# A change to a kernel

A Trainium2 kernel in raw Bass. Each change is traced through the code before it is run; then its result is given, and at the end why.

## The inputs

From the reference program:

~~~python
D_MODEL = 1024
BATCH = 1
SEQ = 256
DEPTH = 2
HEAD_DIM = 64
EPS = 1e-6
A_HEADS = 8
A_PATTERNS = ((128, 1), (512, 4), (2048, 16))
B_Q_HEADS = 8
B_KV_HEADS = 2
B_GROUP = B_Q_HEADS // B_KV_HEADS
B_WINDOW = 128
ATTN_BLOCK = 128
ROPE_THETA = 500000.0
ROT_DIM = HEAD_DIM // 4
C_HEADS = 8
C_KEY_DIM = D_MODEL // C_HEADS
C_VAL_DIM = D_MODEL // C_HEADS
C_CHUNK = 64
D_FF = (7 * D_MODEL) // 2
N_EXPERTS = 8
TOP_K = 2
MOE_BLOCK = 128
N_EVEN = (DEPTH + 1) // 2
N_ODD = DEPTH // 2
A_WIDTH = A_HEADS * HEAD_DIM
B_Q_WIDTH = B_Q_HEADS * HEAD_DIM
B_KV_WIDTH = B_KV_HEADS * HEAD_DIM
IN_ATTN = 3 * A_WIDTH + B_Q_WIDTH + 2 * B_KV_WIDTH
MIX_ATTN = A_WIDTH + B_Q_WIDTH
C_K_WIDTH = C_HEADS * C_KEY_DIM
C_V_WIDTH = C_HEADS * C_VAL_DIM
IN_REC = 2 * C_K_WIDTH + 2 * C_V_WIDTH
kernel_name = "hybrid_dilated_swa_hgrn2_moe"
~~~

The reference program's inputs, by name, type and shape:

~~~text
x: float32 [1, 256, 1024]
positions: int32 [1, 256]
g_mix: float32 [2, 1024]
g_ffn: float32 [2, 1024]
g_final: float32 [1024]
w_in_attn: float32 [1, 1024, 2304]
w_out_attn: float32 [1, 1024, 1024]
attn_sinks: float32 [1, 8]
w_in_rec: float32 [1, 1024, 4096]
rec_lower_bounds: float32 [2, 1024]
rec_norm_g: float32 [1, 1024]
w_out_rec: float32 [1, 1024, 1024]
w_gate_dense: float32 [1, 1024, 3584]
w_up_dense: float32 [1, 1024, 3584]
w_down_dense: float32 [1, 3584, 1024]
w_router: float32 [1, 1024, 8]
w_gate_moe: float32 [1, 8, 1024, 3584]
w_up_moe: float32 [1, 8, 1024, 3584]
w_down_moe: float32 [1, 8, 3584, 1024]
~~~

## The kernel

This version passes the check below. Parts that the changes do not touch are left out, as marked.

~~~python
from contextlib import ExitStack
import numpy as np
import concourse.bass as bass
from concourse import mybir
ALU = mybir.AluOpType
ACT = mybir.ActivationFunctionType
AX = mybir.AxisListType
F32 = mybir.dt.float32
F32R = mybir.dt.float32r
I32 = mybir.dt.int32
U32 = mybir.dt.uint32
U8 = mybir.dt.uint8
P = 128
TT = 2
TOK = P * TT
D = 1024
KC = D // P
EPS = 1e-6
HD = 64
AH, BH, KVH = 8, 8, 2
# ... lines 21 to 25 left out
NE = 8
CAP = 128
HALF = CAP // 2
UNIT = 2048
BLK = 512
RAW = 7
SPL = 3
# ... lines 33 to 38 stand in the diff
BIG = 3.0e38
SCALE = HD ** -0.5
GATE, UP, TR, YB = 0, 2, 4, 6
TB = (4, 5, 2, 3)
# ... lines 43 to 46 left out
OUT_A = ((3, 6), (7, 0))
FILLER = {0: (6, 0, 0, 4), 1: (6, 1, 0, 4), 2: (7, 0, 0, 4), 3: (7, 1, 0, 4), 4: (8, 0, 0, 4), 5: (8, 1, 0, 4),
          8: (9, 0, 0, 2), 9: (9, 1, 0, 2), 11: (9, 0, 2, 4), 12: (9, 1, 2, 4),
          13: (10, 0, 0, 2), 14: (10, 0, 2, 4), 16: (10, 1, 0, 2), 17: (10, 1, 2, 4)}
# ... lines 51 to 63 stand in the diff
EMPTY = 65536
LAST_BLOCK = FIRST_BLOCK[LAST_PLACE]
GU = 4 * FB
DOWN = FCH // 2
# ... lines 68 to 74 left out
class Tally:
    def __init__(self):
        self.count, self.per, self.var, self.rounds = {}, {}, None, 0
    def at(self, key, less=0):
# ... lines 79 to 81 left out
    def step(self, key, by=1):
        self.count[key] = self.count.get(key, 0) + by
        return self.at(key)
    def enter(self, var, per):
        self.var, self.per, self.start = var, per, dict(self.count)
# ... lines 87 to 90 left out
        self.count, self.var = dict(self.start), rounds
def spread(ap, dim, n):
    shape = list(ap.shape)
    assert shape[dim] == 1
    shape[dim] = n
    return ap.broadcast_to(shape)
# ... lines 97 to 99 left out
def build(nc, x, positions, g_mix, g_ffn, g_final, w_in_attn, w_out_attn, attn_sinks, w_in_rec,
# ... lines 101 to 103 left out
    with ctx:
        def sb(name, shape, dt=F32):
            return ctx.enter_context(nc.sbuf_tensor(name, shape, dt))
# ... lines 107 to 109 left out
        w_hi = sb("w_hi", [P, SPL, UNIT], F32R)
        w_lo = sb("w_lo", [P, SPL, UNIT], F32R)
        X = sb("X", [P, TT, D])
        U = sb("U", [P, TT, D])
        t_hi = sb("t_hi", [P, KC, TOK], F32R)
        t_lo = sb("t_lo", [P, KC, TOK], F32R)
        h_hi = sb("h_hi", [P, 2, BLK], F32R)
        h_lo = sb("h_lo", [P, 2, BLK], F32R)
# ... lines 118 to 121 left out
        slots = sb("slots", [P, P])
        iota8 = sb("iota8", [P, 8])
        lev_mask = sb("lev_mask", [P, LEVELS, P], U8)
        col = sb("col", [P, 56])
# ... lines 126 to 130 left out
        ss = sb("ss", [P, 5, 8])
# ... lines 132 to 140 left out
        rt = sb("rt", [P, 12, TT, 8])
# ... lines 142 to 144 left out
        gl = sb("gl", [P, TT])
        ebase = sb("ebase", [P, 8])
        rowf = sb("rowf", [P, 4, TT, 8])
        row_f = sb("row_f", [P, 4, TT, 2])
        row_to = sb("row_to", [P, TT, 2], U32)
        row_from = sb("row_from", [P, TT, 2], U32)
        cnt = sb("cnt", [P, 4])
        kb = sb("kb", [P, NE])
# ... lines 153 to 160 stand in the diff
        slot_f = sb("slot_f", [P, BLOCKS])
        token_at = sb("token_at", [P, LAST_COL + 1], U32)
        slot_at = sb("slot_at", [P, BLOCKS], U32)
        unit_of = sb("unit_of", [P, 1], U32)
        behind_wait = sb("behind_wait", [P, 1], U32)
        token_now = sb("token_now", [P, 1], U32)
        slot_now = sb("slot_now", [P, 1], U32)
        nrounds = sb("nrounds", [P, 2], I32)
        bank = [ctx.enter_context(nc.psum_tensor(f"bank{i}", [P, BLK], F32)) for i in range(8)]
        def w_at(a, n):
            return work[:, a:a + n]
        NH = 2 * AH + BH + 2 * KVH + AH
        proj = w_at(0, TT * NH * HD).rearrange("p (t h d) -> p t h d", t=TT, h=NH)
        qkT = w_at(4608, 13 * TOK).rearrange("p (c n) -> p c n", c=13)
        k_twice = w_at(12544, 2 * TT * P).rearrange("p (t h r d) -> p t h r d", t=TT, h=KVH, r=2)
# ... lines 176 to 195 left out
        ybuf = w_at(4608, D)
        y_hi = [t_lo[:, 4 * m:4 * m + 4, 0:CAP] for m in range(2)]
        y_lo = [t_lo[:, 4 * m:4 * m + 4, CAP:2 * CAP] for m in range(2)]
        beside = w_at(7680, 512).rearrange("p (s c n) -> p s c n", s=2, n=HALF)
# ... lines 200 to 204 left out
        over = w_at(10264, 1)
# ... lines 206 to 211 left out
        SL = w_at(8960, TOK).rearrange("p (t c) -> p t c", t=TT)
        gf = w_at(9216, D)
        gain_row = w_at(5632, D)
# ... lines 215 to 218 left out
        tokens_out = nc.dram_tensor("tokens_out", [TOK + 1, D], F32).ap()
        ids = nc.dram_tensor("ids", [BLOCKS * CAP, 1], F32).ap()
        done = nc.dram_tensor("done", [2 * NE * CAP, D], F32).ap()
# ... lines 222 to 231 left out
        gain_row_in = sem("gain_row_in")
        sinks = sem("sinks")
        loaded = [sem(f"loaded{i}") for i in range(RAW)]
        hi_done, lo_done = sem("hi_done"), sem("lo_done")
        hi_half, lo_half = sem("hi_half"), sem("lo_half")
        unit_done = sem("unit_done")
        full = [sem(f"full{i}") for i in range(8)]
# ... lines 239 to 243 left out
        u_done = sem("u_done")
# ... lines 245 to 252 left out
        roped, keys_twice = sem("roped"), sem("keys_twice")
# ... lines 254 to 268 left out
        last_done = sem("last_done")
        y_half, yh_done, part_sq, bias_set = sem("y_half"), sem("yh_done"), sem("part_sq"), sem("bias_set")
        zero_set, zeroed, shares_set = sem("zero_set"), sem("zeroed"), sem("shares_set")
        rows_set, rows_sent, row_block = sem("rows_set"), sem("rows_sent"), sem("row_block")
        ids_sent, ids_in = sem("ids_sent"), sem("ids_in")
        col_set, slot_set, cleared = sem("col_set"), sem("slot_set"), sem("cleared")
        tab_set, counted = sem("tab_set"), sem("counted")
        beside_done, sum_done, half_stored = sem("beside_done"), sem("sum_done"), sem("half_stored")
        y_stored, y_back = sem("y_stored"), sem("y_back")
        out_done, stored = sem("out_done"), sem("stored")
# ... lines 279 to 301 left out
        FILLS = {GATE: 4, GATE + 1: 3 + 1, UP: 4, UP + 1: 3 + 1, TR: 4, TR + 1: 3, YB: 1, YB + 1: 1}
        FULLS = {GATE + 1: 1, UP + 1: 1, TR: 4, TR + 1: 3}
        ROUND = dict([(f"fill{b}", c) for b, c in FILLS.items()] + [(f"full{b}", c) for b, c in FULLS.items()],
                     unit=FFN_UNITS)
# ... lines 306 to 311 left out
        def _(sp):
# ... lines 313 to 347 left out
            def load_phase(e_down, e_next):
                at = U0 + GU
                for pair in range(2 * FB):
                    load_pair(e_next, pair, at)
                    at += 2
                    if pair >= LAG:
                        load(expert_unit(GU + pair - LAG, e_down), at)
                        at += 1
                for j in range(2 * FB - LAG, DOWN):
                    load(expert_unit(GU + j, e_down), at)
                    at += 1
            for pair in range(2 * FB):
                load_pair(0, pair, U0 + 2 * pair)
            sp.wait_ge(rounds_in, 1)
            e_down = 0
            for place, _ in BEFORE_LOOP[1:]:
# ... lines 364 to 374 stand in the diff
                e_next = sp.value_load(perm[0:1, place:place + 1], min_val=0, max_val=NE - 1)
                load_phase(e_down, e_next)
                e_down = e_next
# ... lines 378 to 380 left out
            for t in range(TT):
                for m, ready in ((1, out_done), (0, out_left)):
                    ms = slice(m * BLK, (m + 1) * BLK)
                    sp.wait_ge(ready, t + 1)
                    sp.dma_start(ov[:, t, ms], outb[:, t, ms]).then_inc(stored, 16)
            sp.wait_ge(stored, 16 * TT * 2)
        @block.gpsimd
        def _(pool):
# ... lines 389 to 394 left out
            pool.affine_select(out=ident[:], in_=ident[:], compare_op=ALU.not_equal, fill=1.0, base=0,
                               pattern=[[-1, P]], channel_multiplier=1).then_inc(consts, 1)
            pool.affine_select(out=tri[:], in_=tri[:], compare_op=ALU.is_gt, fill=0.0, base=0,
                               pattern=[[1, P]], channel_multiplier=-1).then_inc(consts, 1)
# ... lines 399 to 403 left out
            pool.iota(mi[:, 0, P:3 * P], pattern=[[-1, TOK]], base=P, channel_multiplier=1).then_inc(consts, 1)
            pool.iota(mi[:, 1, 0:P], pattern=[[0, P]], base=0, channel_multiplier=1).then_inc(consts, 1)
            pool.iota(mi[:, 1, P:2 * P], pattern=[[1, P]], base=0, channel_multiplier=0).then_inc(consts, 1)
            pool.iota(mi[:, 1, 2 * P:3 * P], pattern=[[1, P]], base=0, channel_multiplier=-1).then_inc(consts, 1)
            pool.memset(mk[:, 0, :], 0.0).then_inc(mk_zero, 1)
            pool.iota(kb[:, 1:NE], pattern=[[-1, NE - 1]], base=-1, channel_multiplier=0,
                      allow_small_or_imprecise_dtypes=True).then_inc(tab_set, 1)
            pool.memset(kb[:, 0:1], 4096.0).then_inc(tab_set, 1)
            for q in range(NE):
                pool.memset(tab[:, 0, q:q + 1], float(FIRST_BLOCK[q] * CAP - 1)).then_inc(tab_set, 1)
            pool.iota(tab[:, 1, 0:SMALL_FROM], pattern=[[CAP, SMALL_FROM]], base=OVER_BLOCK * CAP - CAP - 1,
                      channel_multiplier=0, allow_small_or_imprecise_dtypes=True).then_inc(tab_set, 1)
            pool.iota(tab[:, 1, SMALL_FROM:NE], pattern=[[CAP, NE - SMALL_FROM]],
                      base=(OVER_BLOCK + SMALL_FROM) * CAP - HALF - 1, channel_multiplier=0,
# ... lines 418 to 439 stand in the diff
                      allow_small_or_imprecise_dtypes=True).then_inc(tab_set, 1)
            pool.iota(unit_of[:], pattern=[[0, 1]], base=1, channel_multiplier=0).then_inc(tab_set, 1)
            pool.wait_ge(unit_done, 20)
            pool.memset(zeros, 0.0).then_inc(zero_set, 1)
            pool.memset(empty, float(EMPTY)).then_inc(zero_set, 1)
            pool.wait_ge(zero_set, 2)
            pool.dma_start(tokens_out[TOK:, :], zeros[0:1]).then_inc(zeroed, 16)
            pool.dma_start(ids.rearrange("(r p) o -> r (p o)", p=CAP), empty).then_inc(zeroed, 16)
            for r in (0, *range(2, BLOCKS)):
                pool.dma_start(done[r * CAP:(r + 1) * CAP, :], zeros).then_inc(zeroed, 16)
            pool.wait_ge(zeroed, 16 * ZEROED)
            pool.dma_start(done[CAP:2 * CAP, :], zeros).then_inc(y_stored, 16)
# ... lines 452 to 460 left out
            for j in range(4):
                pool.wait_ge(qp_done, j + 1)
                pair = [w[:, j * BLK:(j + 1) * BLK].rearrange("p (n two) -> p n two", two=2) for w in (qT, kT)]
# ... lines 464 to 478 left out
            def link(ins):
                ins.then_inc(pool_seq, 1)
                seq[0] += 1
                pool.wait_ge(pool_seq, seq[0])
# ... lines 483 to 492 left out
            for r in range(2):
                link(pool.tensor_tensor(rowf[:, 2 + r], rowf[:, 1], rt[:, 6 + r], ALU.mult))
                for half in (4, 2, 1):
                    link(pool.tensor_tensor(rowf[:, 2 + r, :, 0:half], rowf[:, 2 + r, :, 0:half],
                                            rowf[:, 2 + r, :, half:2 * half], ALU.add))
                link(pool.tensor_copy(row_f[:, 0, :, r:r + 1], rowf[:, 2 + r, :, 0:1]))
            pool.tensor_copy(row_to[:], row_f[:, 0]).then_inc(rows_set, 1)
            pool.wait_ge(rows_set, 1)
            for t in range(TT):
# ... lines 502 to 516 stand in the diff
                link(pool.tensor_tensor(in_turn[:, :, 0:half], in_turn[:, :, 0:half], in_turn[:, :, half:2 * half],
# ... lines 518 to 532 stand in the diff
            link(pool.tensor_copy(row_from[:], row_f[:, 2]))
            pool.wait_ge(gate_set, 1)
            for t in range(TT):
                link(pool.tensor_scalar(rt[:, 9, t, :], rt[:, 6, t, :], rt[:, 4, t, 2:3], None, ALU.mult))
                link(pool.tensor_scalar(rt[:, 10, t, :], rt[:, 7, t, :], rt[:, 4, t, 3:4], None, ALU.mult))
            link(pool.tensor_tensor(gates[:, :, 0:NE], rt[:, 9], rt[:, 10], ALU.add))
            pool.wait_ge(rounds_in, 1)
# ... lines 540 to 546 stand in the diff
            done_v = done.rearrange("(r p) d -> p r d", p=CAP)
            done_h = done.rearrange("(r p) d -> p r d", p=HALF)
            pool.wait_ge(free[TR], TR_FREED)
# ... lines 550 to 556 stand in the diff
            pool.wait_ge(cleared, 1)
            pool.wait_ge(slot_set, 1)
            def fetch(col, times):
                at = token_at[:, col:col + 1] if isinstance(col, int) else token_at[:, bass.ds(col, 1)]
                pool.tensor_tensor(token_now[:], at, unit_of[:], ALU.mult).then_inc(col_set, 1)
                pool.wait_ge(col_set, times)
                pool.tensor_tensor(behind_wait[:], unit_of[:], unit_of[:], ALU.mult)
                pool.indirect_dma_start(out=xrow, out_offset=None, in_=tokens_out,
                                        in_offset=bass.IndirectOffsetOnAxis(ap=token_now[:, 0:1], axis=0),
                                        bounds_check=TOK, oob_is_err=False).then_inc(row_block, 16)
            def store_large(col, times):
                at = slot_at[:, col:col + 1] if isinstance(col, int) else slot_at[:, bass.ds(col, 1)]
                pool.tensor_tensor(slot_now[:], at, unit_of[:], ALU.mult).then_inc(slot_set, 1)
                pool.wait_ge(slot_set, times + 1)
                pool.tensor_tensor(behind_wait[:], unit_of[:], unit_of[:], ALU.mult)
                pool.indirect_dma_start(out=done, out_offset=bass.IndirectOffsetOnAxis(ap=slot_now[:, 0:1], axis=0),
                                        in_=ybuf, in_offset=None, bounds_check=BLOCKS * CAP - 1,
                                        oob_is_err=False).then_inc(y_stored, 16)
# ... lines 575 to 587 stand in the diff
            fetch(FIRST_BLOCK[BEFORE_LOOP[2][0]], 2)
# ... lines 589 to 623 stand in the diff
                for r in range(2):
                    pool.indirect_dma_start(out=back[t][r], out_offset=None, in_=done,
                                            in_offset=bass.IndirectOffsetOnAxis(ap=row_from[:, t, r:r + 1], axis=0)
                                            ).then_inc(y_back, 16)
            pool.wait_ge(gf_in, 16)
            for t in range(TT):
                pool.wait_ge(part_sq, t + 1)
                pool.tensor_tensor(outb[:, t, 0:BLK], X[:, t, 0:BLK], gf[:, 0:BLK], ALU.mult).then_inc(prod_done, 1)
        @block.scalar
        def _(act):
            n = Tally()
            def link(ins):
                ins.then_inc(act_seq, 1)
                act.wait_ge(act_seq, n.step("seq"))
            def wait_full(b):
                n.step(f"fill{b}")
                act.wait_ge(full[b], n.step(f"full{b}"))
            def wait_units(k, *banks):
                saw_product(*banks)
# ... lines 643 to 649 stand in the diff
            def drained(*banks):
                for b in banks:
                    act.wait_ge(free[b], n.at(f"fill{b}"))
# ... lines 653 to 715 left out
            def place(nb, b):
                to, src = proj_place(nb, 0, bank[b])
# ... lines 718 to 812 left out
            def hidden_hi(g):
                wait_full(TR + g % 2)
                act.activation(h_hi[:, g % 2, :], bank[TR + g % 2][:], ACT.Copy).then_inc(hh_done, 1)
            def hidden_beside(g):
                wait_full(TR + g % 2)
                both = bank[TR + g % 2][:].rearrange("p (c two n) -> p c two n", two=2, n=HALF)
                act.activation(beside[:, g % 2], both[:, :, 1, :], ACT.Copy).then_inc(beside_done, 1)
            def hidden_hi_small(g):
                act.wait_ge(sum_done, n.step("sum"))
                act.activation(h_pack[:, g % 2, :, 0, :], summed[:, g % 2], ACT.Copy).then_inc(hh_done, 1)
# ... lines 823 to 902 left out
            def hidden(g, small):
                to = start + group_at(g) + SPL
# ... lines 905 to 918 left out
            def phase(small, last=False):
                for w in range(WIDE + 1):
                    if w == 0:
                        hidden(0, small)
                        hidden(1, small)
                    elif w < WIDE:
                        hidden(2 * w, small)
                    gate_rows(w, start + behind_pair(4 * w + 1 if w < WIDE else 4 * w))
                    if w:
                        hidden(2 * w + 1 if w < WIDE else 2 * w, small)
                    if last and w == 1:
                        wait_full(TR)
                        act.activation(ST[:], bank[TR][:, 0:TOK], ACT.Copy).then_inc(free[TR], 1)
# ... lines 932 to 938 stand in the diff
                    gather_hi(t_hi)
                split_to(start + FFN_UNITS + AHEAD)
                results()
            act.activation(epsc[:, 2:3], epsc[:, 0:1], ACT.Silu)
            for w in range(WIDE):
                gate_rows(w, U0 + 8 * w + 4)
                if w == 1:
                    split_to(U0 + 16 + SPL)
                    wait_full(TR)
                    act.activation(token_f[:, 0:LAST_COL], bank[TR][:, 0:LAST_COL], ACT.Copy).then_inc(free[TR], 1)
                    assert n.count[f"fill{TR}"] == TR_FREED
            gate_rows(WIDE, U0 + 8 * WIDE + 2)
            gather_hi(t_lo)
            split_to(start + AHEAD)
            for _, small in BEFORE_LOOP[:-1]:
# ... lines 954 to 974 stand in the diff
            act.activation(y_hi[0], bank[YLAST[0]][:].rearrange("p (c n) -> p c n", c=4), ACT.Copy).then_inc(yh_done, 1)
            act.wait_ge(unit_done, unit_at(start + DOWN))
            act.activation(y_hi[1], bank[YLAST[1]][:].rearrange("p (c n) -> p c n", c=4), ACT.Copy).then_inc(yh_done, 1)
            saw_product(*YLAST)
            def part_square(t, m):
# ... lines 980 to 982 left out
                act.activation(U[:, t, ms], X[:, t, ms], ACT.Square,
                               accum_out=ss[:, 4, 2 * m + t:2 * m + t + 1]).then_inc(part_sq, 1)
# ... lines 985 to 992 left out
            for t in range(TT):
                act.wait_ge(prod_done, t + 1)
                act.wait_ge(inv_done, t + 1)
                act.activation(outb[:, t, 0:BLK], outb[:, t, 0:BLK], ACT.Copy,
                               scale=ss[:, 4, 4 + t:5 + t]).then_inc(out_left, 1)
        @block.vector
        def _(dve):
            n = Tally()
            def link(ins):
                ins.then_inc(dve_seq, 1)
                dve.wait_ge(dve_seq, n.step("seq"))
            def wait_full(b):
                n.step(f"fill{b}")
                dve.wait_ge(full[b], n.step(f"full{b}"))
            def wait_units(k, *banks):
                saw_product(*banks)
# ... lines 1009 to 1015 stand in the diff
            def drained(*banks):
                for b in banks:
                    dve.wait_ge(free[b], n.at(f"fill{b}"))
# ... lines 1019 to 1022 left out
            def split_to(k):
                while n.count.get("half", 0) < 2 * k:
# ... lines 1025 to 1027 left out
                    if at % 2:
                        dve.wait_ge(hi_half, n.step("unit"))
# ... lines 1030 to 1234 left out
            def hidden_lo(g):
                wait_full(TR + g % 2)
                dve.wait_ge(hh_done, n.step("hh"))
                dve.tensor_tensor(h_lo[:, g % 2, :], bank[TR + g % 2][:], h_hi[:, g % 2, :].bitcast(F32),
                                  ALU.subtract).then_inc(free[TR + g % 2], 1)
            def hidden_sum(g):
                wait_full(TR + g % 2)
                dve.wait_ge(beside_done, n.step("beside"))
                both = bank[TR + g % 2][:].rearrange("p (c two n) -> p c two n", two=2, n=HALF)
                dve.tensor_tensor(summed[:, g % 2], both[:, :, 0, :], beside[:, g % 2], ALU.add).then_inc(sum_done, 1)
            def hidden_lo_small(g):
                dve.wait_ge(hh_done, n.step("hh"))
                dve.tensor_tensor(h_pack[:, g % 2, :, 1, :], summed[:, g % 2], h_pack[:, g % 2, :, 0, :].bitcast(F32),
                                  ALU.subtract).then_inc(free[TR + g % 2], 1)
# ... lines 1249 to 1447 left out
            dve.tensor_tensor(mk[:, 1:3, :], R[6], R[7], ALU.add).then_inc(mask_done, 1)
# ... lines 1449 to 1455 left out
            dve.scalar_tensor_tensor(cols[:, :, 0:NE], pos, 1.0, mk[:, 1:3, :], ALU.add, ALU.mult).then_inc(free[4], 1)
            drained(4)
            for t in range(TT):
# ... lines 1459 to 1465 stand in the diff
                                   spread(key.rearrange("p (e o) -> p e o", o=1), 2, NE), ALU.is_gt))
            link(dve.reduce_sum(place_of, ahead, AX.X))
            link(dve.tensor_tensor(is_at, spread(place_of.rearrange("p (e o) -> p e o", o=1), 2, NE),
                                   spread(iota8[:].rearrange("p (o q) -> p o q", o=1), 1, NE), ALU.is_equal))
# ... lines 1470 to 1474 left out
            dve.reduce_max(over[:, 0:1], over8, AX.X).then_inc(counted, 1)
# ... lines 1476 to 1503 left out
            def hidden(g, small):
                to = start + group_at(g) + SPL
# ... lines 1506 to 1512 left out
            def phase(small, last=False):
                for g in range(FB):
                    hidden(g, small)
                    if g % 2 or g == FB - 1:
                        up_rows(g // 2, start + behind_pair(min(2 * g + 1, 2 * FB - 1)))
                    if last and g == 3:
# ... lines 1519 to 1525 stand in the diff
                saw_product(YB, YB + 1)
                n.count["half"] = 2 * (start + AHEAD)
            for w in range(WIDE):
# ... lines 1529 to 1531 left out
            split_to(U0 + 8 * WIDE + 2 + SPL)
            gather_lo(t_lo)
            up_rows(WIDE, U0 + GU)
            for _, small in BEFORE_LOOP[:-1]:
# ... lines 1536 to 1555 stand in the diff
                for t in range(TT):
                    link(dve.scalar_tensor_tensor(X[:, t, :], back[t][r], row_f[:, 3, t, r:r + 1], X[:, t, :],
                                                  ALU.mult, ALU.add))
            dve.wait_ge(last_done, TT + 1)
# ... lines 1560 to 1584 left out
        def _(pe):
# ... lines 1586 to 1594 left out
            def unit():
# ... lines 1596 to 1601 left out
            def triple(o, lh, ll, rh, rl, start, stop):
                pe.matmul(o, lh, rh, start=start, stop=False)
                pe.matmul(o, lh, rl, start=False, stop=False)
                return pe.matmul(o, ll, rh, start=False, stop=stop)
            def pair(o, packed, rh, rl, start, stop):
                pe.matmul(o, packed, rh, start=start, stop=False)
                return pe.matmul(o, packed, rl, start=False, stop=stop)
# ... lines 1609 to 1787 left out
            def down_units(g, tiles, ybanks, groups):
                drained(TR + g % 2)
                per = 4 // tiles
                for u in range(per // 2):
                    s = unit()
                    for c in range(2):
# ... lines 1794 to 1796 left out
                        for t in range(tiles):
                            for m in range(2):
                                hs = slice((cc * tiles + t) * P, (cc * tiles + t + 1) * P)
                                ws = slice(c * D + m * BLK, c * D + (m + 1) * BLK)
# ... lines 1801 to 1804 left out
            def down_unit(j, small=False, into=0, to=(YB, YB + 1)):
                g, u = j // 2, j % 2
                hp = (g + into) % 2
                if u == 0 and (into or g % 2 == 0 or g + 2 >= FB):
                    drained(TR + hp)
                s = unit()
                for c in range(2):
                    if c:
                        unit_rest()
                    hs = slice((u * 2 + c) * P, (u * 2 + c + 1) * P)
                    for m in range(2):
                        ws = slice(c * D + m * BLK, c * D + (m + 1) * BLK)
                        first, fin = j == 0 and c == 0, j == DOWN - 1 and c == 1
                        if small:
                            last = pair(bank[to[m]][:], h_hi[:, hp, hs], w_hi[:, s, ws], w_lo[:, s, ws], first, fin)
                        else:
                            last = triple(bank[to[m]][:], h_hi[:, hp, hs], h_lo[:, hp, hs], w_hi[:, s, ws],
                                          w_lo[:, s, ws], first, fin)
                last.then_inc(unit_done, 1)
            def last_down_unit():
                s = unit()
                for m in range(2):
                    for c in range(2):
                        if m < c:
# ... lines 1829 to 1836 stand in the diff
                for k in kk:
                    at = k - kk[0]
                    if at == len(kk) // 2:
                        unit_rest()
                    for m in range(n_cols // BLK):
                        ws = slice(at * n_cols + m * BLK, at * n_cols + (m + 1) * BLK)
# ... lines 1843 to 1848 left out
                last.then_inc(unit_done, 1)
# ... lines 1850 to 1876 left out
            for m in range(2):
                for c in range(2):
                    if m < c:
                        unit_rest()
                    for t in range(TT):
                        if m == c == t == 1:
                            transposes(X, x_halves, parts=(0, 1), early=2)
                        hs = slice((c * TT + t) * P, (c * TT + t + 1) * P)
                        ws = slice(c * D + m * BLK, c * D + (m + 1) * BLK)
# ... lines 1886 to 2066 left out
            def block_pair(at, rows_t, small):
                if at < 4 * WIDE:
                    to, packed, part, units, banks = (GATE, UP)[at % 4 // 2], small and at % 4 > 1, at % 2, 4, 2
                else:
                    to, packed, part, units, banks = (GATE, UP)[at % 2], small and at % 2 == 1, 0, 2, 1
# ... lines 2072 to 2080 left out
            def phase(small_down, small_next, rows_t, last=False):
                before = n.count["u"]
                for at in range(2 * FB):
                    if at % 4 < 2 and at // 4 * 2 + at % 2 < FB:
                        expert_transposes(at // 4 * 2 + at % 2)
                    block_pair(at, rows_t, small_next)
                    if last and at == 6:
                        pe.wait_ge(last_done, TT)
                        open_bank(TR)
                        for t in range(TT):
                            one_hot = pe.transpose(bank[TR][:, t * P:(t + 1) * P], SL[:, t, :], ident[:])
                        one_hot.then_inc(full[TR], 1)
                    if at == 2 * FB - 1 and not last:
                        row_transposes()
                    if at == LAG:
                        open_bank(YB)
                        open_bank(YB + 1)
                    if at >= LAG:
                        down_unit(at - LAG, small_down)
                for j in range(2 * FB - LAG, DOWN):
                    if last and j == DOWN - 2:
                        drained(UP)
                        expert_transposes(0, into=1)
                    down_unit(j, small_down)
                n.count["u"] = before
            for at in range(2 * FB):
                if at == 8:
# ... lines 2108 to 2113 left out
                    last.then_inc(full[TR], 1)
                block_pair(at, t_hi, False)
                if at == 2 * FB - 2:
                    row_transposes()
# ... lines 2118 to 2137 stand in the diff
            for m in range(2):
                pe.wait_ge(yh_done, m + 1)
                for t in range(TT):
# ... lines 2141 to 2143 left out
                drained(YLAST[m])
                for t in range(TT):
                    pe.matmul(bank[LAST[t][m]][:].rearrange("p (c n) -> p c n", c=4), ST[:, t * P:(t + 1) * P],
                              y_lo[m], start=False, stop=True).then_inc(full[LAST[t][m]], 1)
# ... lines 2148 to 2166 left out
~~~

## The check

Each version is built for the chip and then run in the instruction-level simulator with its race detector on. The run must end, and the outputs must be finite and agree with the reference within bounds. A version can fail by a data race, a semaphore race, a deadlock, NaN or inf, wrong values, a read of memory that it has not written, or a refusal by the build. The simulator fills memory that was never written with NaN and refuses most reads of bytes that still belong to an earlier tile.

## Change 1, to the kernel above

~~~diff
--- before.py
+++ after.py
@@ -33,6 +33,7 @@
 FB = FF // BLK
 FCH = FF // P
 FFN_UNITS = 4 * FB + FCH // 2
+LOOP_UNITS = 2 * FFN_UNITS
 LEAD = RAW + SPL
 AHEAD = 3
 LEVELS = 7
@@ -51,13 +52,13 @@
 SPLIT_AT = {2: 10, 4: 11, 8: 12, 16: 13}
 LAST = ((TR, TR + 1), (GATE, UP))
 YLAST = (GATE + 1, UP + 1)
-SMALL_FROM = 5
-BEFORE_LOOP = ((0, False), (5, True), (1, False))
-LOOP_PLACE = 2
-BEHIND_LOOP = ((6, True), (3, False), (7, True), (4, False))
-LAST_PLACE = 4
-FIRST_BLOCK = (0, 4, 5, 2, 15, 1, 3, 14)
-OVER_BLOCK = 6
+SMALL_FROM = 4
+BEFORE_LOOP = ((0, False), (4, True), (1, False))
+LOOP_SMALL, LOOP_LARGE = 5, 2
+BEHIND_LOOP = ((6, True), (3, False), (7, True))
+LAST_PLACE = 7
+FIRST_BLOCK = (0, 1, 2, 3, 4, 5, 6, 15)
+OVER_BLOCK = 7
 BLOCKS = 2 * NE
 SMALL_COL = BLOCKS
 LAST_COL = 2 * BLOCKS
@@ -153,8 +154,8 @@
         tab = sb("tab", [P, 3, NE])
         perm = sb("perm", [P, NE], I32)
         turn_of = sb("turn_of", [P, NE + 2], I32)
-        half_row = sb("half_row", [P, 2, 14], I32)
-        col_of = sb("col_of", [P, 9], I32)
+        turn_small = sb("turn_small", [P, 1 + NE // 2], I32)
+        block_of = sb("block_of", [P, 17], I32)
         token_id = sb("token_id", [P, TT])
         slot_of = sb("slot_of", [P, BLOCKS])
         token_f = sb("token_f", [P, LAST_COL + 1])
@@ -364,11 +365,12 @@
                 e_next = sp.value_load(perm[0:1, place:place + 1], min_val=0, max_val=NE - 1)
                 load_phase(e_down, e_next)
                 e_down = e_next
-            before = sp.value_load(nrounds[0:1, 0:1], min_val=1, max_val=NE + 1)
+            before = sp.value_load(nrounds[0:1, 0:1], min_val=1, max_val=NE // 2 + 1)
             with sp.Fori(0, before) as i:
-                n.enter(i, {"unit": FFN_UNITS})
-                load_phase(sp.value_load(turn_of[0:1, bass.ds(i, 1)], min_val=0, max_val=NE - 1),
-                           sp.value_load(turn_of[0:1, bass.ds(i + 1, 1)], min_val=0, max_val=NE - 1))
+                n.enter(i, {"unit": LOOP_UNITS})
+                small = sp.value_load(turn_small[0:1, bass.ds(i, 1)], min_val=0, max_val=NE - 1)
+                load_phase(sp.value_load(turn_of[0:1, bass.ds(i, 1)], min_val=0, max_val=NE - 1), small)
+                load_phase(small, sp.value_load(turn_of[0:1, bass.ds(i + 1, 1)], min_val=0, max_val=NE - 1))
                 n.leave(before)
             e_down = sp.value_load(turn_of[0:1, bass.ds(before, 1)], min_val=0, max_val=NE - 1)
             for place, _ in BEHIND_LOOP:
@@ -418,22 +420,14 @@
                       allow_small_or_imprecise_dtypes=True).then_inc(tab_set, 1)
             pool.memset(tab[:, 2, 0:SMALL_FROM], float(CAP)).then_inc(tab_set, 1)
             pool.memset(tab[:, 2, SMALL_FROM:NE], float(HALF)).then_inc(tab_set, 1)
-            for m in range(2):
-                pool.iota(half_row[:, m, 0:8], pattern=[[2, 8]], base=2 * OVER_BLOCK + m,
+            for c, count, step, base in ((0, 2, 1, FIRST_BLOCK[LOOP_LARGE - 1]), (2, 4, 1, OVER_BLOCK),
+                                         (6, 1, 0, 2 * FIRST_BLOCK[LOOP_SMALL] - 1),
+                                         (7, 4, 2, 2 * (OVER_BLOCK + SMALL_FROM) - 1),
+                                         (12, 3, 1, SMALL_COL + OVER_BLOCK + SMALL_FROM + 1),
+                                         (15, 1, 0, SMALL_COL + FIRST_BLOCK[BEHIND_LOOP[0][0]]),
+                                         (16, 1, 0, 2 * FIRST_BLOCK[BEHIND_LOOP[0][0]] - 1)):
+                pool.iota(block_of[:, c:c + count], pattern=[[step, count]], base=base,
                           channel_multiplier=0).then_inc(tab_set, 1)
-                pool.iota(half_row[:, m, 8:9], pattern=[[0, 1]], base=2 * FIRST_BLOCK[BEHIND_LOOP[0][0]],
-                          channel_multiplier=0).then_inc(tab_set, 1)
-                for c, (place, small) in enumerate(BEHIND_LOOP):
-                    pool.iota(half_row[:, m, 9 + c:10 + c], pattern=[[0, 1]],
-                              base=2 * FIRST_BLOCK[place] + (0 if small else m) - 1,
-                              channel_multiplier=0).then_inc(tab_set, 1)
-            pool.wait_ge(roped, 6)
-            for t in range(TT):
-                keys = proj[:, t, 2 * AH + BH:2 * AH + BH + KVH, :].rearrange("p h (r d) -> p h r d", r=1)
-                pool.tensor_copy(k_twice[:, t], spread(keys, 2, 2)).then_inc(keys_twice, 1)
-            pool.iota(col_of[:, 0:8], pattern=[[1, 8]], base=OVER_BLOCK, channel_multiplier=0).then_inc(tab_set, 1)
-            pool.iota(col_of[:, 8:9], pattern=[[0, 1]], base=SMALL_COL + FIRST_BLOCK[BEHIND_LOOP[0][0]],
-                      channel_multiplier=0).then_inc(tab_set, 1)
             pool.iota(token_id[:], pattern=[[P, TT]], base=0, channel_multiplier=1,
                       allow_small_or_imprecise_dtypes=True).then_inc(tab_set, 1)
             pool.iota(slot_of[:], pattern=[[CAP, BLOCKS]], base=0, channel_multiplier=1,
@@ -502,15 +496,6 @@
                 for r in range(2):
                     pool.indirect_dma_start(out=ids, out_offset=bass.IndirectOffsetOnAxis(ap=row_to[:, t, r:r + 1], axis=0),
                                             in_=token_id[:, t:t + 1], in_offset=None).then_inc(ids_sent, 16)
-            pool.wait_ge(gain_row_in, 16)
-            for t in range(TT):
-                pool.tensor_scalar(U[:, t, :], X[:, t, :], ss[:, 3, 4 + t:5 + t], None, ALU.mult).then_inc(u_done, 1)
-            for t in range(TT):
-                pool.wait_ge(u_done, TT + t)
-                pool.tensor_tensor(U[:, t, :], U[:, t, :], gain_row, ALU.mult).then_inc(u_done, 1)
-            pool.wait_ge(u_done, 2 * TT)
-            for t in range(TT):
-                pool.dma_start(tokens_out[t * P:(t + 1) * P, :], U[:, t, :]).then_inc(rows_sent, 16)
             link(pool.tensor_tensor(in_turn, is_at.rearrange("p e q -> p q e"),
                                     spread(iota8[:].rearrange("p (o e) -> p o e", o=1), 1, NE), ALU.mult))
             for half in (4, 2, 1):
@@ -518,15 +503,27 @@
                                         ALU.add))
             turn = in_turn[:, :, 0]
             link(pool.tensor_copy(perm[:], turn))
-            link(pool.tensor_copy(turn_of[:, 0:2], turn[:, LOOP_PLACE - 1:LOOP_PLACE + 1]))
-            link(pool.tensor_copy(turn_of[:, 2:NE + 2], turn))
-            link(pool.tensor_scalar(nrounds[:, 0:1], over[:, 0:1], float(NE), 1.0, ALU.mult, ALU.add))
+            link(pool.tensor_copy(turn_of[:, 0:2], turn[:, LOOP_LARGE - 1:LOOP_LARGE + 1]))
+            link(pool.tensor_copy(turn_of[:, 2:2 + SMALL_FROM], turn[:, 0:SMALL_FROM]))
+            link(pool.tensor_copy(turn_small[:, 0:1], turn[:, LOOP_SMALL:LOOP_SMALL + 1]))
+            link(pool.tensor_copy(turn_small[:, 1:], turn[:, SMALL_FROM:]))
+            link(pool.tensor_scalar(nrounds[:, 0:1], over[:, 0:1], float(NE // 2), 1.0, ALU.mult, ALU.add))
             behind = SMALL_COL + FIRST_BLOCK[BEHIND_LOOP[0][0]]
-            link(pool.tensor_scalar(col_of[:, 0:1], over[:, 0:1], float(OVER_BLOCK - behind), float(behind), ALU.mult,
+            first_over = SMALL_COL + OVER_BLOCK + SMALL_FROM
+            link(pool.tensor_scalar(block_of[:, 11:12], over[:, 0:1], float(first_over - behind), float(behind), ALU.mult,
                                     ALU.add))
             pool.tensor_copy(nrounds[:, 1:2], nrounds[:, 0:1]).then_inc(rounds_in, 1)
             pool.wait_ge(ids_sent, 16 * 2 * TT)
             pool.dma_start(by_block[:], ids.rearrange("(r p) o -> r (p o)", p=CAP)).then_inc(ids_in, 16)
+            pool.wait_ge(gain_row_in, 16)
+            for t in range(TT):
+                pool.tensor_scalar(U[:, t, :], X[:, t, :], ss[:, 3, 4 + t:5 + t], None, ALU.mult).then_inc(u_done, 1)
+            for t in range(TT):
+                pool.wait_ge(u_done, TT + t)
+                pool.tensor_tensor(U[:, t, :], U[:, t, :], gain_row, ALU.mult).then_inc(u_done, 1)
+            pool.wait_ge(u_done, 2 * TT)
+            for t in range(TT):
+                pool.dma_start(tokens_out[t * P:(t + 1) * P, :], U[:, t, :]).then_inc(rows_sent, 16)
             pool.memset(xrow, 0.0).then_inc(cleared, 1)
             link(pool.tensor_scalar(row_f[:, 1], row_f[:, 0], LAST_BLOCK * CAP - 0.5, None, ALU.is_lt))
             link(pool.tensor_tensor(row_f[:, 2], row_f[:, 0], row_f[:, 1], ALU.mult))
@@ -540,7 +537,9 @@
             e_last = pool.value_load(perm[0:1, LAST_PLACE:LAST_PLACE + 1], min_val=0, max_val=NE - 1)
             link(pool.tensor_copy(gl[:].rearrange("p (t o) -> p t o", o=1), cols[:, :, bass.ds(e_last, 1)]))
             for t in range(TT):
-                pool.tensor_scalar(SL[:, t, :], slots[:], gl[:, t:t + 1], None, ALU.is_equal).then_inc(last_done, 1)
+                pool.tensor_scalar(SL[:, t, :].rearrange("p (r n) -> p r n", r=2),
+                                   spread(slots[:, 0:HALF].rearrange("p (r n) -> p r n", r=1), 1, 2), gl[:, t:t + 1],
+                                   None, ALU.is_equal).then_inc(last_done, 1)
             pool.wait_ge(last_done, TT)
             pool.tensor_copy(gl[:].rearrange("p (t o) -> p t o", o=1),
                              gates[:, :, bass.ds(e_last, 1)]).then_inc(last_done, 1)
@@ -550,7 +549,7 @@
             link(pool.tensor_scalar(slot_f[:], token_f[:, 0:BLOCKS], TOK - 0.5, float(EMPTY), ALU.is_gt, ALU.mult))
             link(pool.tensor_tensor(slot_f[:], slot_f[:], slot_of[:], ALU.add))
             pool.tensor_copy(slot_at[:], slot_f[:]).then_inc(slot_set, 1)
-            link(pool.tensor_scalar(token_f[:, LAST_COL:LAST_COL + 1], token_f[:, LAST_BLOCK:LAST_BLOCK + 1], float(TOK),
+            link(pool.tensor_scalar(token_f[:, LAST_COL:LAST_COL + 1], token_f[:, SMALL_COL + LAST_BLOCK:SMALL_COL + LAST_BLOCK + 1], float(TOK),
                                     None, ALU.min))
             link(pool.tensor_copy(token_at[:], token_f[:]))
             pool.wait_ge(rows_sent, 16 * TT)
@@ -575,13 +574,14 @@
             def results_ready(rounds):
                 pool.wait_ge(free[YB], Y_FREED[0] + 1 + rounds)
                 pool.wait_ge(free[YB + 1], Y_FREED[1] + 1 + rounds)
-            def store_small(half_block, halves_before):
-                pool.dma_start(done_h[:, bass.ds(half_block, 1), :], ybuf[0:HALF]).then_inc(half_stored, 16)
+            def store_small(less, halves_before):
+                pool.dma_start(done_h[:, bass.ds(less + 1, 1), :], ybuf[0:HALF]).then_inc(half_stored, 16)
                 pool.wait_ge(half_stored, 16 * halves_before + 16)
-                pool.dma_start(done_h[:, bass.ds(half_block, 1), :], ybuf[HALF:CAP],
+                pool.tensor_tensor(behind_wait[:], unit_of[:], unit_of[:], ALU.mult)
+                pool.dma_start(done_h[:, bass.ds(less + 1, 1), :], ybuf[HALF:CAP],
                                accum_op=ALU.add).then_inc(y_stored, 16)
-            def half_block(m, c):
-                return pool.value_load(half_row[0:1, m, c:c + 1], min_val=0, max_val=4 * NE - 2)
+            def block_at(c, most):
+                return pool.value_load(block_of[0:1, bass.ds(c, 1)], min_val=0, max_val=most)
             rounds_past = U0 + GU + 2 * FB * 2 + 2 * FB - LAG
             fetch(SMALL_COL + FIRST_BLOCK[BEFORE_LOOP[1][0]], 1)
             pool.wait_ge(unit_done, U0 + GU - 1)
@@ -589,35 +589,37 @@
             results_ready(0)
             store_large(FIRST_BLOCK[BEFORE_LOOP[0][0]], 1)
             pool.wait_ge(unit_done, rounds_past)
-            fetch(FIRST_BLOCK[LOOP_PLACE], 3)
+            fetch(SMALL_COL + FIRST_BLOCK[LOOP_SMALL], 3)
             results_ready(1)
-            store_small(2 * FIRST_BLOCK[BEFORE_LOOP[1][0]], 0)
-            before = pool.value_load(nrounds[0:1, 0:1], min_val=1, max_val=NE + 1)
-            ahead_of = [half_block(0, 9 + c) for c in range(4)]
+            store_small(2 * FIRST_BLOCK[BEFORE_LOOP[1][0]] - 1, 0)
+            before = pool.value_load(nrounds[0:1, 0:1], min_val=1, max_val=NE // 2 + 1)
+            behind_large = block_at(before, BLOCKS - 1)
+            behind_small = pool.value_load(block_of[0:1, 16:17], min_val=0, max_val=2 * BLOCKS - 2)
             with pool.Fori(0, before) as i:
-                pool.wait_ge(unit_done, i * FFN_UNITS + (rounds_past + FFN_UNITS))
-                col = pool.value_load(col_of[0:1, bass.ds(i, 1)], min_val=0, max_val=LAST_COL)
-                fetch(col, i + 4)
-                results_ready(i + 2)
-                store_large(i + FIRST_BLOCK[LOOP_PLACE - 1], i + 2)
-            for q in range(4):
+                pool.wait_ge(unit_done, i * LOOP_UNITS + (rounds_past + FFN_UNITS))
+                large, next_large = block_at(i, BLOCKS - 1), block_at(i + 1, BLOCKS - 1)
+                fetch(next_large, i * 2 + 4)
+                results_ready(i * 2 + 2)
+                store_large(large, i + 2)
+                pool.wait_ge(unit_done, i * LOOP_UNITS + (rounds_past + 2 * FFN_UNITS))
+                next_small, small = block_at(i + 11, LAST_COL), block_at(i + 6, 2 * BLOCKS - 2)
+                fetch(next_small, i * 2 + 5)
+                results_ready(i * 2 + 3)
+                store_small(small, i + 1)
+            for q in range(3):
                 past = rounds_past + FFN_UNITS * (1 + q)
-                if q < 3:
-                    pool.wait_ge(unit_done, before * FFN_UNITS + past)
-                    place, small = BEHIND_LOOP[q + 1]
-                    fetch(SMALL_COL + FIRST_BLOCK[place] if small else LAST_COL if place == LAST_PLACE else FIRST_BLOCK[place],
-                          before + (4 + q))
-                results_ready(before + (2 + q))
+                if q < 2:
+                    pool.wait_ge(unit_done, before * LOOP_UNITS + past)
+                    fetch(LAST_COL if q else FIRST_BLOCK[BEHIND_LOOP[1][0]], before * 2 + (4 + q))
+                results_ready(before * 2 + (2 + q))
                 if q == 0:
-                    store_large(before + FIRST_BLOCK[LOOP_PLACE - 1], before + 2)
-                elif q == 2:
+                    store_large(behind_large, before + 2)
+                elif q == 1:
+                    store_small(behind_small, before + 1)
+                else:
+                    pool.tensor_tensor(row_f[:, 3, 0], row_f[:, 1, 0], rt[:, 4, 0, 2:4], ALU.mult).then_inc(shares_set, 1)
                     store_large(FIRST_BLOCK[BEHIND_LOOP[1][0]], before + 3)
-                else:
-                    if q == 3:
-                        pool.tensor_tensor(row_f[:, 3, 0], row_f[:, 1, 0], rt[:, 4, 0, 2:4],
-                                           ALU.mult).then_inc(shares_set, 1)
-                    store_small(ahead_of[q - 1] + 1, (q + 1) // 2)
-            pool.wait_ge(y_stored, before * 16 + 16 * 7)
+            pool.wait_ge(y_stored, before * 32 + 16 * 6)
             pool.tensor_tensor(row_f[:, 3, 1], row_f[:, 1, 1], rt[:, 4, 1, 2:4], ALU.mult).then_inc(shares_set, 1)
             pool.wait_ge(shares_set, TT)
             for t in range(TT):
@@ -643,7 +645,7 @@
                 act.wait_ge(unit_done, unit_at(k))
             def unit_at(k):
                 k += n.rounds * FFN_UNITS
-                return k if n.var is None else n.var * FFN_UNITS + k
+                return k if n.var is None else n.var * LOOP_UNITS + k
             def saw_product(*banks):
                 for b in banks:
                     n.step(f"fill{b}")
@@ -932,7 +934,8 @@
                 if last:
                     split_to(start + FFN_UNITS - 2 + SPL)
                     act.wait_ge(unit_done, unit_at(start + FFN_UNITS - 2))
-                    hidden_hi(1)
+                    hidden_beside(1)
+                    hidden_hi_small(1)
                 else:
                     split_to(start + behind_pair(2 * FB - 1) + SPL)
                     act.wait_ge(unit_done, unit_at(start + behind_pair(2 * FB - 1)))
@@ -954,21 +957,27 @@
                 phase(small)
                 n.rounds += 1
             act.wait_ge(rounds_in, 1)
-            before = act.value_load(nrounds[0:1, 0:1], min_val=1, max_val=NE + 1)
+            before = act.value_load(nrounds[0:1, 0:1], min_val=1, max_val=NE // 2 + 1)
             with act.Fori(0, before) as i:
-                n.enter(i, dict(ROUND, **{f"loaded{r}": 16 * FFN_UNITS // RAW for r in range(RAW)}, stored=16))
+                n.enter(i, dict({k: 2 * c for k, c in ROUND.items()}, sum=7, stored=32,
+                                **{f"loaded{r}": 16 * LOOP_UNITS // RAW for r in range(RAW)}))
                 phase(False)
+                n.rounds += 1
+                phase(True)
+                n.rounds -= 1
                 n.leave(before)
             phase(False)
             n.rounds += 1
             for _, small in BEHIND_LOOP[:-1]:
-                phase(small, small and n.rounds == 5)
+                phase(small, n.rounds == 4)
                 n.rounds += 1
-            hidden_hi(0)
+            hidden_beside(0)
+            hidden_hi_small(0)
             for g in range(2, 7):
                 split_to(start + 2 * (g - 2) + 2 + SPL)
                 act.wait_ge(unit_done, unit_at(start + 2 * (g - 2) + 2))
-                hidden_hi(g + 1)
+                hidden_beside(g + 1)
+                hidden_hi_small(g + 1)
             split_to(start + DOWN)
             act.activation(epsc[:, 2:3], epsc[:, 0:1], ACT.Sqrt)
             act.wait_ge(y_half, 1)
@@ -1009,7 +1018,7 @@
                 dve.wait_ge(unit_done, unit_at(k))
             def unit_at(k):
                 k += n.rounds * FFN_UNITS
-                return k if n.var is None else n.var * FFN_UNITS + k
+                return k if n.var is None else n.var * LOOP_UNITS + k
             def saw_product(*banks):
                 for b in banks:
                     n.step(f"fill{b}")
@@ -1459,7 +1468,7 @@
                 dve.tensor_scalar(S[:, t, :], slots[:], cols[:, t, 0:1], ss[:, 3, 4 + t:5 + t], ALU.is_equal,
                                   ALU.mult).then_inc(s_done, 1)
             wait_full(5)
-            dve.wait_ge(tab_set, 2 + NE + 21)
+            dve.wait_ge(tab_set, 2 + NE + 14)
             tokens = bank[5][:, 0:NE]
             link(dve.scalar_tensor_tensor(key, tokens, float(NE), kb[:], ALU.mult, ALU.add))
             link(dve.tensor_tensor(ahead, spread(key.rearrange("p (o e) -> p o e", o=1), 1, NE),
@@ -1519,7 +1528,8 @@
                         saw(TR)
                 if last:
                     split_to(start + FFN_UNITS - 2 + SPL)
-                    hidden_lo(1)
+                    hidden_sum(1)
+                    hidden_lo_small(1)
                 else:
                     gather_lo(t_hi)
                 split_to(start + FFN_UNITS + AHEAD)
@@ -1536,20 +1546,25 @@
                 phase(small)
                 n.rounds += 1
             dve.wait_ge(rounds_in, 1)
-            before = dve.value_load(nrounds[0:1, 0:1], min_val=1, max_val=NE + 1)
+            before = dve.value_load(nrounds[0:1, 0:1], min_val=1, max_val=NE // 2 + 1)
             with dve.Fori(0, before) as i:
-                n.enter(i, dict(ROUND, th=2, hh=7))
+                n.enter(i, dict({k: 2 * c for k, c in ROUND.items()}, th=4, hh=14, beside=7))
                 phase(False)
+                n.rounds += 1
+                phase(True)
+                n.rounds -= 1
                 n.leave(before)
             phase(False)
             n.rounds += 1
             for _, small in BEHIND_LOOP[:-1]:
-                phase(small, small and n.rounds == 5)
+                phase(small, n.rounds == 4)
                 n.rounds += 1
-            hidden_lo(0)
+            hidden_sum(0)
+            hidden_lo_small(0)
             for g in range(2, 7):
                 split_to(start + 2 * (g - 2) + 2 + SPL)
-                hidden_lo(g + 1)
+                hidden_sum(g + 1)
+                hidden_lo_small(g + 1)
             split_to(start + DOWN)
             dve.wait_ge(y_back, 16 * 2 * TT)
             for r in range(2):
@@ -1829,8 +1844,7 @@
                             unit_rest()
                         hs = slice((2 + c) * P, (3 + c) * P)
                         ws = slice(c * D + m * BLK, c * D + (m + 1) * BLK)
-                        last = triple(bank[YLAST[m]][:], h_hi[:, 1, hs], h_lo[:, 1, hs],
-                                      w_hi[:, s, ws], w_lo[:, s, ws], False, c == 1)
+                        last = pair(bank[YLAST[m]][:], h_hi[:, 1, hs], w_hi[:, s, ws], w_lo[:, s, ws], False, c == 1)
                     last.then_inc((y_half, unit_done)[m], 1)
             def expert_unit(to, kk, s, rows_t, packed):
                 n_cols = UNIT // len(kk)
@@ -2118,20 +2132,20 @@
             phase(False, True, t_lo)
             phase(True, False, t_hi)
             pe.wait_ge(rounds_in, 1)
-            before = pe.value_load(nrounds[0:1, 0:1], min_val=1, max_val=NE + 1)
+            before = pe.value_load(nrounds[0:1, 0:1], min_val=1, max_val=NE // 2 + 1)
             with pe.Fori(0, before) as i:
-                n.enter(i, {k: c for k, c in dict(ROUND, row=16).items() if k[:4] != "full"})
-                phase(False, False, t_hi)
+                n.enter(i, {k: 2 * c for k, c in dict(ROUND, row=16).items() if k[:4] != "full"})
+                phase(False, True, t_hi)
+                phase(True, False, t_hi)
                 n.leave(before)
             phase(False, True, t_hi)
             phase(True, False, t_hi)
-            phase(False, True, t_hi)
-            phase(True, False, t_hi, last=True)
+            phase(False, True, t_hi, last=True)
             expert_transposes(1, into=1)
             for b in YLAST:
                 open_bank(b)
             for j in range(DOWN - 1):
-                down_unit(j, into=1, to=YLAST)
+                down_unit(j, True, into=1, to=YLAST)
                 if j % 2 and j // 2 + 2 < FB:
                     expert_transposes(j // 2 + 2, into=1)
             last_down_unit()
~~~

### Trace

1. The diff, in order.
- `LOOP_UNITS = 2 * FFN_UNITS`; new place tables: `SMALL_FROM`, `BEFORE_LOOP`, `BEHIND_LOOP`, `FIRST_BLOCK`, `OVER_BLOCK`, `LAST_PLACE`.
- `half_row` and `col_of` become `turn_small` [P, 5] and `block_of` [P, 17].
- SP: two `load_phase` calls per trip, counted by `LOOP_UNITS`.
- Pool setup: one iota loop over `block_of` (`tab_set`). The `half_row` and `col_of` iotas go, and so does a block on `roped`, `proj`, `k_twice` and `keys_twice`.
- Pool routing: the `U` scaling and its `tokens_out` DMAs move below the `ids_in` DMA; `turn_of`, `turn_small`, `nrounds` and `block_of[:, 11:12]` are written.
- Pool: `SL` repeats 64 slots twice; the last column of `token_f` reads the small column.
- Pool stores and fetches: `store_small`, `block_at`, the new loop and tail; `y_stored` target `before * 32 + 16 * 6`.
- ACT, DVE: two phases per trip; the last expert uses the small hidden path.
- DVE: `tab_set` wait becomes `2 + NE + 14`.
- PE: two phases per trip; `pair` for the last expert.

2. Unit arithmetic. `D_FF` is 3584, so FB = 7, FCH = 28, FFN_UNITS = 28 + 14 = 42 and LOOP_UNITS = 84. The per-ring step is 16 * 84 / 7 = 192, a whole number. ACT and DVE compute `n.var * LOOP_UNITS + k` with `n.rounds` raised by one for the second phase, which adds 42. The Pool waits `i * LOOP_UNITS + (rounds_past + FFN_UNITS)` and then `+ 2 * FFN_UNITS`. These agree.

3. `tab_set`. Does the DVE target still match? The old 21 was 2 iotas of `tab[:, 1]`, 2 memsets of `tab[:, 2]`, 2 * (1 + 1 + 4) = 12 of `half_row`, 2 of `col_of`, and `token_id`, `slot_of`, `unit_of`. The new count is 2 + 2 + 7 + 3 = 14. The target 2 + 8 + 14 = 24 is exactly the total.

4. `block_of` contents. Columns 0, 1 hold 1, 2. Columns 2 to 5 hold 7, 8, 9, 10. Column 6 holds 2 * 5 - 1 = 9. Columns 7 to 10 hold 21, 23, 25, 27. Columns 12 to 14 hold 28, 29, 30. Column 15 holds 22 and column 16 holds 11. Column 11 is skipped by the iotas; is it read unwritten? `link(pool.tensor_scalar(block_of[:, 11:12], over...` writes it, with a semaphore wait, before any load: 22 for over = 0, 27 for over = 1. It is written in time.

5. Trips. With over = 0, before = 1: i = 0 stores large block 1, fetches block 2, then fetches column 22 and stores half row 9 + 1 = 10, which is block 5. Afterwards `behind_large` = 2 and `behind_small` = 11, half row 12, block 6. With over = 1, before = 5: large blocks are 1, 2, 7, 8, 9, then 10; small half rows are 10, 22, 24, 26, 28, blocks 5, 11, 12, 13, 14. At i = 4, `next_small` is `block_of[15]` = 22. Every index is at most 15, inside the 17 columns. `turn_of[2:6]` takes places 0 to 3 and `turn_small[1:5]` places 4 to 7, matching those blocks.

6. Pool counters. `fetch` takes times 1, 2, 3, then 2i + 4 and 2i + 5, then 2*before + 4 and + 5: consecutive. `store_large` takes 1, i + 2, before + 2, before + 3; each waits one more because of the initial `slot_set`. `store_small` has halves_before 0, i + 1, before + 1. `y_stored` totals one zeroing DMA, two stores before the loop, two per trip and three behind: 16 * (6 + 2 * before). It equals the new target.

7. The last expert. `SL` compares slots 0 to 63 in both halves, so both 64-column halves select the same tokens, as the packed path needs. `hidden_beside` waits full, `hidden_sum` waits `beside_done`, `hidden_hi_small` waits `sum_done`, `hidden_lo_small` waits `hh_done` and frees TR. The in-loop adjustments `sum=7`, `beside=7`, `hh=14` match seven groups in the one small phase. The `y_lo` and gather parts of the tail are left out and settle nothing here.

8. The moved `U` block keeps its waits on `gain_row_in` and `u_done`, and `rows_sent` is still awaited before the fetches. It does not delay `rounds_in` in a cycle visible here: its inputs are the norm statistic and the gain load. No fault is seen.

9. The removed block in Pool setup. It read:
`pool.wait_ge(roped, 6)`
`pool.tensor_copy(k_twice[:, t], spread(keys, 2, 2)).then_inc(keys_twice, 1)` for t = 0, 1.
Is it put back elsewhere? A search of every added line finds no `k_twice`, no `keys_twice` and no `roped`. The other moved block, on `U`, reappears as added lines; this one does not. `k_twice = w_at(12544, ...)` and the declaration `roped, keys_twice = sem("roped"), sem("keys_twice")` remain.

10. Who depends on it? `k_twice` has TT * P columns for each of two KV heads, each key vector doubled to 128 columns; `qkT` with 13 chunks receives transposed heads. Its consumer, and the wait on `keys_twice`, are in left-out, unchanged lines. The Trainium skill says engines run their own streams and synchronise only through semaphores, so a reader on another engine needs that wait, and the passing kernel has the semaphore for this purpose alone. Could a left-out line also raise it to 2? The diff shows both increments deleted and adds none. Any unchanged wait sized for those copies is short by two. The counter is then short for ever, since no later instruction supplies it.

11. Consequence. The consumer of the keys, with TensorE the natural one for transposes, stops at its wait on `keys_twice`. Attention, routing and the Pool's own waits such as `qp_done` or `ids_sent` lie downstream. Were the wait absent, the read would meet unwritten or stale bytes in `work`, but a semaphore with no waiter would be pointless and the passing kernel would have raced.

12. Weighing. The loop rewrite closes in its counts and tables. The loss of the only printed `keys_twice` producer is met in the attention layer, before any expert work, and on every schedule. The forecast is a deadlock on `keys_twice`; a read of unwritten `k_twice` is the weaker alternative, with the waiter's line not printed.

Verdict before the run: it deadlocks (chance of passing: 4 in 100).

### Result

The version deadlocked.

~~~text
DeadlockException: Deadlock detected!
simulate(): machine quiescent with 10 timeline(s) still parked — deadlock:
  The program has branches, so an instruction said to be still to come may never run.
  Core 0: PE is stuck at I-10072 (EventSemaphore, just before kernel.py:1683): keys_twice (Sem156) is 0 and must be >= 2. Nothing found on this core adds to it.
  Core 0: ACT is stuck at I-2899 (Activation, kernel.py:723): full3 (Sem125) is 2 and must be >= 3. PE I-10076 (Matmult, kernel.py:1683) would add 1, but comes 4 instructions after I-10072, where PE is stuck; 13 more instructions would add to it.
  Core 0: PL is stuck at I-2234 (Memset, kernel.py:437): unit_done (Sem121) is 9 and must be >= 20. PE I-10171 (Matmult, kernel.py:1620) would add 1, but comes 81 instructions after I-10072, where PE is stuck; 401 more instructions would add to it.
  Core 0: SP is stuck at I-85 (DMACopy, kernel.py:332): lo_done (Sem118) is 11 and must be >= 12. DVE I-6251 (TensorTensor, kernel.py:1045) would add 1, but comes 27 instructions after I-6212, where DVE is stuck; 399 more instructions would add to it.
  Core 0: DVE is stuck at I-6212 (EventSemaphore, just before kernel.py:1187): full3
~~~

## Why change 1 failed

Another version passed the same check. Against the failing version:

~~~diff
--- before.py
+++ after.py
@@ -156,6 +156,7 @@
         turn_of = sb("turn_of", [P, NE + 2], I32)
         turn_small = sb("turn_small", [P, 1 + NE // 2], I32)
         block_of = sb("block_of", [P, 17], I32)
+        behind_half = sb("behind_half", [P, 1], U32)
         token_id = sb("token_id", [P, TT])
         slot_of = sb("slot_of", [P, BLOCKS])
         token_f = sb("token_f", [P, LAST_COL + 1])
@@ -428,6 +429,10 @@
                                          (16, 1, 0, 2 * FIRST_BLOCK[BEHIND_LOOP[0][0]] - 1)):
                 pool.iota(block_of[:, c:c + count], pattern=[[step, count]], base=base,
                           channel_multiplier=0).then_inc(tab_set, 1)
+            pool.wait_ge(roped, 6)
+            for t in range(TT):
+                keys = proj[:, t, 2 * AH + BH:2 * AH + BH + KVH, :].rearrange("p h (r d) -> p h r d", r=1)
+                pool.tensor_copy(k_twice[:, t], spread(keys, 2, 2)).then_inc(keys_twice, 1)
             pool.iota(token_id[:], pattern=[[P, TT]], base=0, channel_multiplier=1,
                       allow_small_or_imprecise_dtypes=True).then_inc(tab_set, 1)
             pool.iota(slot_of[:], pattern=[[CAP, BLOCKS]], base=0, channel_multiplier=1,
@@ -577,7 +582,7 @@
             def store_small(less, halves_before):
                 pool.dma_start(done_h[:, bass.ds(less + 1, 1), :], ybuf[0:HALF]).then_inc(half_stored, 16)
                 pool.wait_ge(half_stored, 16 * halves_before + 16)
-                pool.tensor_tensor(behind_wait[:], unit_of[:], unit_of[:], ALU.mult)
+                pool.tensor_tensor(behind_half[:], unit_of[:], unit_of[:], ALU.mult)
                 pool.dma_start(done_h[:, bass.ds(less + 1, 1), :], ybuf[HALF:CAP],
                                accum_op=ALU.add).then_inc(y_stored, 16)
             def block_at(c, most):
~~~

The change deletes the Pool block that waits `roped` for 6 and issues `pool.tensor_copy(k_twice[:, t], spread(keys, 2, 2)).then_inc(keys_twice, 1)` for t = 0 and 1. No added line restores it. PE still waits for the two increments: at I-10072 `keys_twice` is 0 and must be at least 2, and the message finds nothing on the core that adds to it.

The rest follows. PE I-10076, which would raise `full3` from 2 towards 3, comes after the stuck instruction, so ACT parks and DVE is stuck on `full3`. Pool then parks at the memset behind `pool.wait_ge(unit_done, 20)` with 9, and SP parks on `lo_done` at 11 of 12.

The repair puts back the `roped` wait and both copies with their increments. That is a cure: it restores the data in `k_twice` as well as the count. The repair also gives `store_small` its own scratch `behind_half` in place of `behind_wait`; that line adds nothing to `keys_twice` and comes after the place where Pool is parked, so it has no part in this deadlock. The deciding rule comes from the code and the message: a wait whose producers are gone is never met. The Trainium skill's page on debugging hangs names an unsatisfiable set of semaphore waits as a usual cause of a kernel hang, so a chip would be expected to time out too; not run.

The trace in hindsight. The forecast was right, and for the real cause. Step 9 decided it by finding the deleted copies with no replacement, and step 10 drew the shortfall of two. Step 5 is false in "Every index is at most 15": `behind_small` loads `block_of[0:1, 16:17]`, index 16, still inside the 17 columns. Step 7 is false in tying `hh=14` to the one small phase: only `sum=7` and `beside=7` belong to it, while `hh=14` counts seven groups in each of the two phases of a trip. The value in the code is right. The other recounted figures hold: 14 and 24 for `tab_set`, 192 per ring, six fixed `y_stored` increments. Steps 10 and 11 inferred the PE wait from left-out lines; the message confirms it, with a target of 2, and so settles the alternative of an unwaited read of `k_twice`. It also shows Pool held at `unit_done`, before `qp_done`. Step 7 left the `y_lo` and gather lines open, and this run does not reach them.

To carry over. When a change rewrites a run of setup instructions on one engine, list every semaphore that the removed lines increment and find each increment again among the added lines, or the wait on it lowered to match, above all for an unrelated block that sat between the replaced ones.
